# A change to a kernel

A Trainium2 kernel in raw Bass. Each change is traced through the code before it is run; then its result is given, and at the end why.

## The inputs

From the reference program:

~~~python
D_MODEL = 1024
BATCH = 1
SEQ = 256
DEPTH = 2
N_A_LAYERS = DEPTH // 2
N_B_LAYERS = DEPTH - N_A_LAYERS
N_DENSE = (DEPTH + 1) // 2
N_MOE = DEPTH // 2
RMS_EPS = 1e-6
A_HEADS = 4
A_INNER = D_MODEL
A_HEAD_DIM = A_INNER // A_HEADS
A_CONV = 4
A_CHUNK = 64
B_HEADS = 16
B_HEAD_DIM = D_MODEL // B_HEADS
B_KV_GROUPS = 4
B_REP = B_HEADS // B_KV_GROUPS
CMP_LEN = 32
CMP_STRIDE = 16
CMP_HIDDEN = 256
SEL_BLOCK = 64
SEL_TOPN = 16
WINDOW = 512
NSA_Q_BLOCK = 32
FORCED_SCORE = 1e4
FFN_DENSE = 2816
N_EXPERTS = 8
TOP_K = 2
FFN_EXPERT = 3584
FFN_TOKEN_BLOCK = 128
kernel_name = "yoco_mlstm_nsa_moe_block"
_drawn_inputs = setup_inputs
def setup_inputs(seed: int = 0) -> dict:
    key = jax.random.key(seed)
    ks = jax.random.split(key, 24)
    f32 = jnp.float32
    def nrm(k, shape, s):
        return jax.random.normal(k, shape, f32) * s
    D = D_MODEL
    HD = B_HEADS * B_HEAD_DIM
    GD = B_KV_GROUPS * B_HEAD_DIM
    i_bias = nrm(ks[4], (N_A_LAYERS, A_HEADS), 0.1)
    f_bias = jnp.linspace(3.0, 6.0, A_HEADS, dtype=f32)[None, :] + nrm(ks[5], (N_A_LAYERS, A_HEADS), 0.1)
    return {
        "x": nrm(ks[0], (BATCH, SEQ, D), 1.0),
        "norm_mix": 1.0 + nrm(ks[1], (DEPTH, D), 0.02),
        "norm_ffn": 1.0 + nrm(ks[2], (DEPTH, D), 0.02),
        "a_w_in": nrm(ks[3], (N_A_LAYERS, D, 4 * A_INNER + 2 * A_HEADS), D ** -0.5),
        "a_b_gate": jnp.concatenate([i_bias, f_bias], axis=-1),
        "a_conv": nrm(ks[6], (N_A_LAYERS, A_CONV, 2 * A_INNER), A_CONV ** -0.5),
        "a_norm_h": 1.0 + nrm(ks[7], (N_A_LAYERS, A_INNER), 0.02),
        "a_w_out": nrm(ks[8], (N_A_LAYERS, A_INNER, D), A_INNER ** -0.5),
        "norm_kv": 1.0 + nrm(ks[9], (D,), 0.02),
        "b_w_kv": nrm(ks[10], (D, 6 * GD), D ** -0.5),
        "b_cmp_pos": nrm(ks[11], (CMP_LEN, 2, B_HEAD_DIM), 0.02),
        "b_cmp_w1": nrm(ks[12], (2, CMP_LEN * B_HEAD_DIM, CMP_HIDDEN), (CMP_LEN * B_HEAD_DIM) ** -0.5),
        "b_cmp_w2": nrm(ks[13], (2, CMP_HIDDEN, B_HEAD_DIM), CMP_HIDDEN ** -0.5),
        "b_w_q": nrm(ks[14], (N_B_LAYERS, D, HD + 3 * B_HEADS), D ** -0.5),
        "b_b_gate": nrm(ks[15], (N_B_LAYERS, 3 * B_HEADS), 0.02),
        "b_w_out": nrm(ks[16], (N_B_LAYERS, HD, D), HD ** -0.5),
        "f_w_gu": nrm(ks[17], (N_DENSE, D, 2 * FFN_DENSE), D ** -0.5),
        "f_w_down": nrm(ks[18], (N_DENSE, FFN_DENSE, D), FFN_DENSE ** -0.5),
        "m_router": nrm(ks[19], (N_MOE, D, N_EXPERTS), D ** -0.5),
        "m_w_gu": nrm(ks[20], (N_MOE, N_EXPERTS, D, 2 * FFN_EXPERT), D ** -0.5),
        "m_w_down": nrm(ks[21], (N_MOE, N_EXPERTS, FFN_EXPERT, D), FFN_EXPERT ** -0.5),
        "norm_final": 1.0 + nrm(ks[22], (D,), 0.02),
    }
def setup_inputs(seed=0):
    import zlib
    import numpy as np
    out = dict(_drawn_inputs(seed))
    spreads = {}
    factors = {'norm_kv': 2.724, 'b_cmp_pos': 3.321, 'b_b_gate': 5.025, 'norm_final': 2.824}
    for name, (base, spread) in spreads.items():
        noise = np.random.default_rng([zlib.crc32(name.encode()), seed]).standard_normal(out[name].shape)
        drawn = base * np.exp(spread * noise) if base else spread * noise
        out[name] = __import__('jax').numpy.asarray(drawn.astype(out[name].dtype))
    for name, factor in factors.items():
        out[name] = (out[name] * factor).astype(out[name].dtype)
    return out
~~~

## The kernel

This version passes the check below. Parts that the changes do not touch are left out, as marked.

~~~python
import concourse.bass as bass
from concourse import mybir
from contextlib import ExitStack
P = 128
D, T = 1024, 256
NT, KD = T // P, D // P
HA, DA = 4, 256
HB, DB, G, R = 16, 64, 4, 4
NC_, CL, CS = 15, 32, 16
CH = 256
FD, NE, FE = 2816, 8, 3584
EPS = 1e-6
NEG = -1e30
ORDER = [(t, g) for half in (0, 2) for t in (1, 0) for g in (half, half + 1)]
FIRST_T = ORDER[0][0]
SLOT = 2048
RAW, EXTRA, SPLIT = 8, 3, 4
RING = RAW + EXTRA
UP_SLOTS, DOWN_SLOTS = 28, 14
JOB_SLOTS = UP_SLOTS + DOWN_SLOTS
PAIRS, PAIRS_MAX = NE // 2, NE // 2 + 4
CAP_B = 64
COLS = 2 * PAIRS_MAX + 2
# ... lines 24 to 29 stand in the diff
C_CONV = C_GAIN + 56
C_BIF = C_CONV + 64
C_BG = C_BIF + 2
C_POS = C_BG + 48
C_W2 = C_POS + 32
C_WS = C_W2 + 256
WS = 72
C_END = C_WS + KD * WS
def trunk(nc, x, packed, wts, moe, norm_ffn1, norm_final, out):
    F32, FR, I32 = mybir.dt.float32, mybir.dt.float32r, mybir.dt.int32
    ALU, ACT, AX = mybir.AluOpType, mybir.ActivationFunctionType, mybir.AxisListType
    ctx = ExitStack()
    ctx.enter_context(nc.allow_non_contiguous_dma("weights"))
    edge = [(nc.sbuf_base + 31) // 32 * 32]
    def sb(name, shape, dt=F32, at=None):
        size = 4
        for n in shape[1:]:
            size *= n
        if at is None:
            at = edge[0]
            edge[0] = (at + size + 31) // 32 * 32
        return nc.alloc_sbuf_tensor_at(name, list(shape), dt, offset=at), at
    raw, raw_at = sb("raw", [P, RAW, SLOT])
    w_hi, _ = sb("w_hi", [P, SPLIT, SLOT], FR)
    w_lo, _ = sb("w_lo", [P, RAW, SLOT], FR, raw_at)
    xs, _ = sb("xs", [P, NT, D])
    xn, xn_at = sb("xn", [P, NT, D])
    ht_hi, ht_at = sb("ht_hi", [P, KD, T], FR)
    ht_lo, _ = sb("ht_lo", [P, KD, T], FR)
    at_hi, a0 = sb("at_hi", [P, 22 * T], FR)
    at_lo, _ = sb("at_lo", [P, 22 * T], FR)
    arena_end = edge[0]
# ... lines 62 to 141 left out
    B = [ctx.enter_context(nc.psum_tensor(f"bank{i}", [P, 512], F32)) for i in range(8)]
# ... lines 143 to 165 left out
    s_g, s_silu, s_u, s_mul = sem("gate_half"), sem("silu_done"), sem("up_half"), sem("act_done")
    s_tp, s_tph, s_tpl = sem("act_transposed"), sem("at_hi_ready"), sem("at_lo_ready")
    s_kva, s_kvd = sem("kv_copied_act"), sem("kv_copied_dve")
    s_xf, s_xch = sem("blocks_ready"), sem("blocks_hi")
    s_hid, s_hidt, s_hidc = sem("hidden_ready"), sem("hidden_transposed"), sem("hidden_t_copied")
    s_w2, s_kc = sem("compressed"), sem("compressed_copied")
    s_qc = sem("q_copied")
    s_ng, s_ngb, s_nge = sem("nsa_gates"), sem("nsa_gates_biased"), sem("nsa_gates_exp")
    s_cs, s_cb, s_ce, s_cp = sem("cmp_scores"), sem("cmp_biased"), sem("cmp_exp"), sem("cmp_probs")
    s_ct, s_ctc = sem("cmp_transposed"), sem("cmp_t_copied")
    s_as, s_ab, s_ae = sem("att_scores"), sem("att_biased"), sem("att_exp")
    s_cf, s_sca, s_scd = sem("coefficients_ready"), sem("att_scaled_act"), sem("att_scaled_dve")
    s_at, s_atc, s_av = sem("att_transposed"), sem("att_t_copied"), sem("att_out")
    s_aoh, s_aol = sem("att_out_hi"), sem("att_out_lo")
    s_hgx = sem("gained")
    s_lg, s_le, s_lex = sem("logits"), sem("logits_shifted"), sem("logits_exp")
    s_lgt, s_lgc = sem("logits_turned"), sem("logits_copied")
    s_selm, s_rank, s_tab = sem("chosen"), sem("ranked"), sem("jobs_ready")
    s_sel, s_gs, s_sgc = sem("one_hot"), sem("places"), sem("places_copied")
    s_ga, s_gr, s_gt = sem("gathered"), sem("gathered_copied"), sem("gathered_transposed")
    s_gah, s_gal = sem("gathered_hi"), sem("gathered_lo")
    s_gc, s_gates = sem("place_gates_copied"), sem("token_gates_ready")
    s_gab, s_grb, s_gtb, s_gb = sem("b_gathered"), sem("b_gathered_copied"), sem("b_gathered_transposed"), sem("b_rows_ready")
    s_bsilu, s_bact = sem("b_silu_done"), sem("b_act_done")
    s_bt, s_bat = sem("b_act_transposed"), sem("b_at_ready")
    s_yh, s_yl, s_yb, s_scat, s_fin = sem("y_hi_ready"), sem("y_lo_ready"), sem("b_y_ready"), sem("scattered"), sem("final_ready")
    QK0, V0, O0, WO0 = 0, 8, 12, 16
    FF0, DN0, KV0, W10, VV0, BO0, N0 = 20, 42, 53, 59, 65, 67, 71
    Q_SLOT = (57, 58, 63, 64)
    def job_slot(e, s):
        return moe[e, s, :, :].rearrange("e p n -> p (e n)")
    def splits_before(n):
# ... lines 198 to 205 stand in the diff
        r = max((n - N0 - UP_SLOTS) // (2 * JOB_SLOTS), 0)
        return splits_before(n) + r * (-JOB_SLOTS % SPLIT)
    def hi_free(n):
        p = n - 1
        while not is_split(p) or hi_order(p) > hi_order(n) - SPLIT:
            p -= 1
        return p + 1
    def hi_freed(i, n):
        if isinstance(i, int):
            return hi_free(n + i * (2 * JOB_SLOTS))
        return i * (2 * JOB_SLOTS) + (hi_free(n + 4 * JOB_SLOTS) - 4 * JOB_SLOTS)
    TURNS = [n % RAW for n in range(N0 - RAW, N0 - 4)] + [RAW, RAW + 1] + [n % RAW for n in range(N0 - 4, N0)] + [RAW + 2]
    EXTRA_FREE = (VV0 + 2, VV0 + 2, N0)
    ROUND = 2 * JOB_SLOTS
    def buffer(n):
        if n < N0:
            return n % RAW
        r = max((n - N0 - UP_SLOTS) // ROUND, 0)
        return TURNS[(n - N0 + r * (-ROUND % RING)) % RING]
    N_TABLE = N0 + UP_SLOTS + 5 * ROUND
    load_count, load_after, last_in = [], [], {}
    for n in range(N_TABLE):
        b = buffer(n)
        before = last_in.get(b)
        load_after.append(before + 1 if before is not None else EXTRA_FREE[b - RAW] if b >= RAW else 0)
        load_count.append(16 if before is None else load_count[before] + 16)
        last_in[b] = n
    def landing(i, n):
        if isinstance(i, int):
            return load_count[n + i * ROUND]
        step = load_count[n + 3 * ROUND] - load_count[n + 2 * ROUND]
        return i * step + (load_count[n + 2 * ROUND] - 2 * step)
    def freed(i, n):
        if isinstance(i, int):
            return load_after[n + i * ROUND]
        return i * ROUND + (load_after[n + 2 * ROUND] - 2 * ROUND)
    def slot_raw(n):
        b = buffer(n)
        return raw[:, b, :] if b < RAW else more[b - RAW][:, :]
    def slot_lo(n):
        b = buffer(n)
        return w_lo[:, b, :] if b < RAW else more_lo[b - RAW][:, :]
    def weights(buf, n, b):
        at = w_hi[:, hi_order(n) % SPLIT, :] if buf is w_hi else slot_raw(n) if buf is raw else slot_lo(n)
        return at.rearrange("p (a b) -> p a b", b=b)
    def head(n):
        t, g = ORDER[n // R]
        return t, R * g + n % R
    def cmp_tile(i):
        return FIRST_T if i == 0 else 1 - FIRST_T
    def conv_bank(s, b):
        return B[s % 3][:, b * 256:b * 256 + 256] if s else B[6 + b][:, 0:256]
    def num_banks(h):
        return (B[4], B[5]) if h == HA - 1 else (B[6], B[7])
    def tile_ready(engine, sem_, c, t, n):
        if t == 0:
            engine.wait_ge(sem_, c + 1)
# ... lines 263 to 273 stand in the diff
    @block.sync
    def _(sp):
        def load(n, src, i=0):
            if n >= RAW:
                sp.wait_ge(s_used, freed(i, n))
            sp.dma_start(slot_raw(n), src).then_inc(landed[buffer(n)], 16)
        sp.dma_start(xs[:, 0, :], x[0, 0:P, :]).then_inc(s_x[0], 16)
        sp.dma_start(xs[:, 1, :], x[0, P:T, :]).then_inc(s_x[1], 16)
        for n in range(N0):
            load(n, wts[n, :, :])
            if n == 0:
                sp.dma_start(pk[:], packed).then_inc(s_pk, 16)
        for s in range(UP_SLOTS):
            load(N0 + s, job_slot(slice(0, 1), s))
        sp.wait_ge(s_tab, 1)
# ... lines 289 to 301 stand in the diff
            e_b = expert(i * 2 + 2)
            phase_loads(i, N0 + UP_SLOTS, e_b, expert(i * 2 + 1))
            phase_loads(i, N0 + UP_SLOTS + JOB_SLOTS, expert(i * 2 + 3), e_b)
        for i in range(PAIRS - 2):
            round_loads(i)
        with sp.Fori(PAIRS - 2, rounds) as i:
            round_loads(i)
        e_b = expert(rounds * 2 + 2)
        phase_loads(rounds, N0 + UP_SLOTS, e_b, expert(rounds * 2 + 1))
        phase_loads(rounds, N0 + UP_SLOTS + JOB_SLOTS, None, e_b)
        sp.wait_ge(s_used, rounds * (2 * JOB_SLOTS) + (N0 + UP_SLOTS + JOB_SLOTS))
        sp.dma_start(gfb[:], norm_final.partition_broadcast(P).rearrange("p a d -> p (a d)")).then_inc(s_gfb, 16)
        for n in range(4):
            t, half = divmod(n, 2)
            w = slice(half * 512, half * 512 + 512)
            sp.wait_ge(s_fin, n + 1)
            sp.dma_start(out[0, t * P:(t + 1) * P, w], xn[:, t, w]).then_inc(s_out, 16)
        sp.wait_ge(s_out, 16 * 4)
    @block.gpsimd
    def _(pool):
        n = [0]
        g = nc.gpsimd
        def step(ins):
            n[0] += 1
            ins.then_inc(s_pc, 1)
            pool.wait_ge(s_pc, n[0])
        step(g.memset(ident[:], 0.0))
        step(g.affine_select(out=ident[:], in_=ident[:], compare_op=ALU.not_equal, fill=1.0, base=0,
                             pattern=[[-1, P]], channel_multiplier=1))
        step(g.memset(consts[:, 0:1], -0.5))
        step(g.memset(consts[:, 1:2], 1.0))
# ... lines 333 to 400 left out
    def _(act):
# ... lines 402 to 458 left out
        for s in range(8):
            split_to(s + AHEAD)
# ... lines 461 to 469 left out
        split_to(V0 + AHEAD)
# ... lines 471 to 475 left out
        for c in range(2):
            split_to(V0 + 2 * c + 1 + AHEAD)
# ... lines 478 to 496 left out
        for h in range(HA):
            if h == 3:
                head_out(3)
            split_to(O0 + h + AHEAD)
# ... lines 501 to 504 left out
        split_to(WO0 + AHEAD - 1)
# ... lines 506 to 521 left out
        for c in range(6):
            n = FF0 + 4 * c
            width = 512 if c < 5 else 256
            split_to(n + (1 if c < 5 else 0) + AHEAD)
# ... lines 526 to 533 left out
            split_to(n + (3 if c < 5 else 1) + AHEAD)
        dense_high(5)
        split_to(KV0 - 1 + AHEAD)
# ... lines 537 to 539 left out
        for i in range(4):
            split_to(KV0 + i + AHEAD)
# ... lines 542 to 554 left out
        def q_copied(i):
            split_to(Q_SLOT[i] + AHEAD)
# ... lines 557 to 561 left out
        for c in range(2):
            split_to(W10 + 2 * c + 1 + AHEAD)
# ... lines 564 to 613 left out
        for n in range(2 * HB):
            first = sc[:, n % SC, 0:P * (head(n)[0] + 1)]
            act.wait_ge(s_cf, n + 1)
            a(first, first, ACT.Copy, scale=coef[:, 0, n:n + 1]).then_inc(s_sca, 1)
# ... lines 618 to 652 left out
        def gathered_rows(h, bank, a_job):
            act.wait_ge(s_ga, a_job * 2 + (h + 1))
            a(rows_g[:, h * 512:(h + 1) * 512], bank[:, :], ACT.Copy).then_inc(s_gr, 1)
        def gathered_high(h, bank, a_job):
            act.wait_ge(s_gt, a_job * 2 + (h + 1))
            a(ht_hi[:, 2 * h:2 * h + 2, :].rearrange("p k (o t) -> p (k o) t", o=2),
              bank[:, :].rearrange("p (k t) -> p k t", k=4), ACT.Copy).then_inc(s_gah, 1)
# ... lines 660 to 670 left out
        for h in range(2):
            gathered_rows(h, B[h], 0)
        for h in range(2):
            gathered_high(h, B[4 + h], 0)
        places_copied(0, 0)
        def phase(i, first, up, up_plus, down, gather, gather_job):
            paired = up is not None and down is not None
            length = (UP_SLOTS if up is not None else 0) + (DOWN_SLOTS if down is not None else 0)
            nxt = [TURN]
            def split(m):
                while nxt[0] <= min(m, length - 1 + (TURN if gather is not None else 0)):
                    n = first + nxt[0]
                    if is_split(n):
                        act.wait_ge(landed[buffer(n)], landing(i, n))
                        act.wait_ge(s_used, hi_freed(i, n))
                        a(w_hi[:, hi_order(n) % SPLIT, :], slot_raw(n), ACT.Copy).then_inc(s_hi, 1)
                    nxt[0] += 1
            def used(m):
                act.wait_ge(s_used, i * (2 * JOB_SLOTS) + (first + m + 1))
            def high_a(c, plus):
                act.wait_ge(s_tp, (i + plus) * 7 + (11 + c + 1))
                a(at_hi[:, 4 * c * P:(4 * c + 4) * P], B[4 + c % 2][:, :], ACT.Copy).then_inc(s_tph, 1)
            def silu_b(c):
                if c >= 2:
                    act.wait_ge(s_bact, i * 7 + (c - 1))
                a(sgb[:, c % 2, :], B[0][:, 0:256], ACT.Silu).then_inc(s_bsilu, 1)
            def turned_b(c):
                act.wait_ge(s_bt, i * 7 + (c + 1))
                src = B[4 + c % 2][:, 0:256].rearrange("p (b o t) -> p o b t", b=2, o=2)
                a(at_b[:, 4 * c:4 * c + 4, :].rearrange("p (o b) t -> p o b t", o=2), src, ACT.Copy).then_inc(s_bat, 1)
            for m in range(DOWN_SLOTS):
                c, h = divmod(m, 2)
                if up is None:
                    if m == 0:
# ... lines 705 to 731 stand in the diff
                    if up == 0 and m == gather + 3:
# ... lines 733 to 744 stand in the diff
                    for h in range(2):
                        if h == 0:
                            act.wait_ge(s_y, i + (9 + 1))
                        else:
                            used(length - 1)
                        a(y_hi[:, h * 512:(h + 1) * 512], B[2 + h][:, :], ACT.Copy, scale=gcol[:, 0:1]).then_inc(s_yh, 1)
                else:
                    used(length - 1)
                    a(y_b[:], B[0 if up is None else 2][:, :], ACT.Copy, scale=gcol[:, 1:2]).then_inc(s_yb, 1)
            if up is not None:
                split(length - 1 + TURN)
        phase(0, N0, 0, 0, None, 3, 1)
        act.wait_ge(s_tab, 1)
        rounds = act.value_load(tab[0:1, 0:1], min_val=PAIRS - 1, max_val=PAIRS_MAX - 1)
        def both_phases(i):
            phase(i, N0 + UP_SLOTS, 1, 0, 0, 3, i * 2 + 2)
            phase(i, N0 + UP_SLOTS + JOB_SLOTS, 0, 1, 1, 3, i * 2 + 3)
        for i in range(PAIRS - 2):
            both_phases(i)
        with act.Fori(PAIRS - 2, rounds) as i:
            both_phases(i)
        phase(rounds, N0 + UP_SLOTS, 1, 0, 0, None, None)
        phase(rounds, N0 + UP_SLOTS + JOB_SLOTS, None, 0, 1, None, None)
        for n in range(4):
            t, half = divmod(n, 2)
            w = slice(half * 512, half * 512 + 512)
            act.wait_ge(s_xu, rounds * 8 + (17 + n))
            a(junk[:, t, w], xs[:, t, w], ACT.Square, scale=D ** -0.5,
              accum_out=stats[:, 56 + 2 * t + half:57 + 2 * t + half]).then_inc(s_sq, 1)
    @block.vector
    def _(dve):
# ... lines 776 to 818 left out
        def residual(stage, banks, last_slot, parts=range(4)):
            for n in parts:
                b = banks[n]
                t, half = divmod(n, 2)
# ... lines 823 to 830 left out
        first = slice(0, SLOT // 2), slice(SLOT // 2, SLOT)
        v.tensor_tensor(w_lo[:, 0, first[0]], raw[:, 0, first[0]], w_hi[:, 0, first[0]].bitcast(F32), ALU.subtract).then_inc(s_half0, 1)
        ht_low(0, 0, pairs=(0, 1))
        v.tensor_tensor(w_lo[:, 0, first[1]], raw[:, 0, first[1]], w_hi[:, 0, first[1]].bitcast(F32), ALU.subtract).then_inc(s_lo, 1)
# ... lines 835 to 854 left out
        for s in range(8):
            split_to(s + AHEAD)
# ... lines 857 to 875 left out
        split_to(V0 + AHEAD - 1)
# ... lines 877 to 881 left out
        split_to(O0 + AHEAD - 1)
# ... lines 883 to 900 left out
        for h in range(HA):
            if h + 1 < HA:
                weighted(h + 1)
            if h < 3:
                split_to(O0 + h + AHEAD)
# ... lines 906 to 936 left out
        for c in range(6):
            n = FF0 + 4 * c
            width = 512 if c < 5 else 256
            split_to(n + (1 if c < 5 else 0) + AHEAD)
            if c:
                dense_low(c - 1)
            split_to(n + (3 if c < 5 else 1) + AHEAD)
# ... lines 944 to 951 left out
        split_to(KV0 - 2 + AHEAD)
# ... lines 953 to 956 left out
        def token_blocks():
            for c in range(2):
# ... lines 959 to 961 left out
                for g in range(G):
                    src = ct[:, c, g, :]
                    blocks = bass.AP(src.tensor, src.offset, [list(src.ap[0]), [2, 16], [CS, NC_]])
# ... lines 965 to 972 left out
        for i in range(4):
            split_to(KV0 + i + AHEAD)
# ... lines 975 to 986 left out
        split_to(Q_SLOT[2] + AHEAD)
# ... lines 988 to 1033 left out
        def head_scale(n):
# ... lines 1035 to 1041 left out
            last = sc[:, n % SC, lk:2 * lk]
            v.tensor_scalar(last, last, coef[:, 1, n:n + 1], None, ALU.mult).then_inc(s_scd, 1)
# ... lines 1044 to 1131 left out
        def ids(first, n):
            return iot[:, first:first + n].rearrange("p (k o) -> p k o", o=1).broadcast_to([P, n, NE])
        def spread(table, src, first, n, cols):
            pick = picks[:, first:first + n, :].rearrange("p (o k) e -> p o k e", o=1).broadcast_to([P, NT, n, NE])
# ... lines 1136 to 1139 left out
        def job_tables(part):
# ... lines 1141 to 1149 left out
            elif part == 1:
# ... lines 1151 to 1154 left out
            elif part == 2:
                step(v.tensor_tensor(above, above, tie, ALU.add))
                step(v.tensor_reduce(order, above, AX.X, ALU.add))
            elif part == 3:
# ... lines 1159 to 1163 left out
            elif part == 4:
# ... lines 1165 to 1168 left out
            elif part == 5:
                step(v.tensor_tensor(over, cnt, cap, ALU.is_gt))
                step(v.tensor_tensor_scan(rank, ones[:, 0:NE], over, 0.0, ALU.mult, ALU.add))
            elif part == 6:
# ... lines 1173 to 1176 left out
            elif part == 7:
# ... lines 1178 to 1186 left out
            elif part == 8:
# ... lines 1188 to 1190 left out
            elif part == 9:
                spread(gatej, r[9], 1, NE - 1, early)
            elif part == 10:
# ... lines 1194 to 1199 left out
        def gathered_low(h, bank, n):
            dve.wait_ge(s_gah, n * 2 + (h + 1))
            v.tensor_tensor(ht_lo[:, 2 * h:2 * h + 2, :].rearrange("p k t -> p (k t)"), bank[:, :],
                            ht_hi[:, 2 * h:2 * h + 2, :].rearrange("p k t -> p (k t)").bitcast(F32),
                            ALU.subtract).then_inc(s_gal, 1)
        for part in range(6):
            job_tables(part)
        for h in range(2):
            gathered_low(h, B[4 + h], 0)
        split_to(N0 - 1 + TURN)
        def phase(i, first, up, up_plus, down, gather, gather_job):
            paired = up is not None and down is not None
            length = (UP_SLOTS if up is not None else 0) + (DOWN_SLOTS if down is not None else 0)
            nxt = [TURN]
            def split(m):
                while nxt[0] <= min(m, length - 1 + (TURN if gather is not None else 0)):
                    n = first + nxt[0]
                    if is_split(n):
                        dve.wait_ge(s_hi, i * JOB_SLOTS + (splits_before(n) + 1))
                        v.tensor_tensor(slot_lo(n), slot_raw(n), w_hi[:, hi_order(n) % SPLIT, :].bitcast(F32),
                                        ALU.subtract).then_inc(s_lo, 1)
                    nxt[0] += 1
            def low_a(c, plus):
                dve.wait_ge(s_tph, (i + plus) * 7 + (11 + c + 1))
                dst = slice(4 * c * P, (4 * c + 4) * P)
                v.tensor_tensor(at_lo[:, dst], B[4 + c % 2][:, :], at_hi[:, dst].bitcast(F32), ALU.subtract).then_inc(s_tpl, 1)
            def product_a(c):
                dve.wait_ge(s_used, i * (2 * JOB_SLOTS) + (first + up_slot(c, 1, 1, paired) + 1))
                dve.wait_ge(s_silu, (i + up_plus) * 7 + (12 + c + 1))
                dve.wait_ge(s_tp, (i + up_plus) * 7 + (11 + c))
                v.tensor_tensor(av[:, 0, :], sg[:, 0, :], B[1][:, :], ALU.mult).then_inc(s_mul, 1)
            def product_b(c):
                dve.wait_ge(s_used, i * (2 * JOB_SLOTS) + (first + up_slot(c, 1, 1, paired) + 1))
                dve.wait_ge(s_bsilu, i * 7 + (c + 1))
                if c >= 2:
                    dve.wait_ge(s_bt, i * 7 + (c - 1))
                v.tensor_tensor(avb[:, c % 2, :], sgb[:, c % 2, :], B[1][:, 0:256], ALU.mult).then_inc(s_bact, 1)
            for m in range(DOWN_SLOTS):
                c, h = divmod(m, 2)
# ... lines 1239 to 1257 stand in the diff
                    job_tables(7 + 2 * m)
                if gather is not None:
                    if m == gather:
# ... lines 1261 to 1270 stand in the diff
                    for h in range(2):
                        dve.wait_ge(s_yh, i * 2 + (h + 1))
                        v.scalar_tensor_tensor(y_lo[:, h * 512:(h + 1) * 512], B[2 + h][:, :], gcol[:, 0:1],
                                               y_hi[:, h * 512:(h + 1) * 512].bitcast(F32), ALU.mult, ALU.subtract).then_inc(s_yl, 1)
                    split(length - 1 + TURN)
                for n, bank in enumerate(scatter_banks(gather is None)):
                    t, half = divmod(n, 2)
                    dve.wait_ge(s_scat, i * 8 + (4 * down + n + 1))
                    dve.wait_ge(s_xu, i * 8 + (4 * down + 9 + n))
                    xv = xs[:, t, half * 512:(half + 1) * 512]
                    v.tensor_tensor(xv, xv, B[bank][:, :], ALU.add).then_inc(s_xu, 1)
                    if up is not None:
                        split(length - 1 + min(AHEAD + n, TURN))
            if up is not None:
                split(length - 1 + TURN)
        phase(0, N0, 0, 0, None, 3, 1)
        dve.wait_ge(s_tab, 1)
        rounds = dve.value_load(tab[0:1, 0:1], min_val=PAIRS - 1, max_val=PAIRS_MAX - 1)
        def both_phases(i):
            phase(i, N0 + UP_SLOTS, 1, 0, 0, 3, i * 2 + 2)
            phase(i, N0 + UP_SLOTS + JOB_SLOTS, 0, 1, 1, 3, i * 2 + 3)
        for i in range(PAIRS - 2):
            both_phases(i)
        with dve.Fori(PAIRS - 2, rounds) as i:
            both_phases(i)
        phase(rounds, N0 + UP_SLOTS, 1, 0, 0, None, None)
        phase(rounds, N0 + UP_SLOTS + JOB_SLOTS, None, 0, 1, None, None)
        dve.wait_ge(s_gfb, 16)
        for t in range(NT):
            inv = stats[:, 18 + t:19 + t]
            dve.wait_ge(s_rstd, 4 * NT + t + 1)
# ... lines 1302 to 1305 left out
    def _(pe):
        mm = nc.tensor.matmul
        def mm3(out_, sh, sl, mh, ml, first, last):
            mm(out_, sh, mh, start=first, stop=False)
            mm(out_, sh, ml, start=False, stop=False)
            return mm(out_, sl, mh, start=False, stop=last)
        def wait_slot(n, i=None):
            pe.wait_ge(s_lo, (n if i is None else i * JOB_SLOTS + n) + 1)
# ... lines 1314 to 1344 left out
        def features(n, bank, fresh=None, hi=ht_hi, lo=ht_lo):
# ... lines 1346 to 1354 left out
        def wide(n, b, banks, kt0, nkt, first, last, sem_, hi=hth, lo=htl, fresh=None):
            wait_slot(n)
            for t in range(NT):
                for k in range(nkt):
                    if t == 0:
                        fresh_k(fresh, kt0 + k)
                    ins = mm3(B[banks[t]][:, 0:b], hi(kt0 + k, t), lo(kt0 + k, t), weights(w_hi, n, b)[:, k, :],
                              weights(w_lo, n, b)[:, k, :], first and k == 0, last and k == nkt - 1)
                if last and t == 0:
                    ins.then_inc(sem_, 1)
            ins.then_inc(s_used, 1)
        def down(n, banks, kt0, first, last, hi=hth, lo=htl, fresh=None):
            wait_slot(n)
            fresh_k(fresh, kt0, 2)
            for t in range(NT):
                for half in range(2):
                    for k in range(2):
                        w = slice(half * 512, half * 512 + 512)
                        ins = mm3(B[banks[2 * t + half]][:, :], hi(kt0 + k, t), lo(kt0 + k, t),
                                  weights(w_hi, n, 1024)[:, k, w], weights(w_lo, n, 1024)[:, k, w],
                                  first and k == 0, last and k == 1)
                    if last and 2 * t + half < 3:
                        ins.then_inc(s_y, 1)
            ins.then_inc(s_used, 1)
        def down_two(n, banks, kt0, first, last, turns, fresh=None):
            for t in range(NT):
                for half in range(2):
                    for s in range(2):
# ... lines 1383 to 1387 left out
                        for k in range(2):
                            kt = kt0 + 2 * s + k
                            ins = mm3(B[banks[2 * t + half]][:, :], hth(kt, t), htl(kt, t),
                                      weights(w_hi, n + s, 1024)[:, k, w], weights(w_lo, n + s, 1024)[:, k, w],
                                      first and s == 0 and k == 0, last and s == 1 and k == 1)
                        if t == 1 and half == 1:
                            ins.then_inc(s_used, 1)
                        elif last and s == 1:
# ... lines 1396 to 1398 left out
        def small_features(bank, fresh=None):
# ... lines 1400 to 1453 left out
        def numerator(h):
# ... lines 1455 to 1458 left out
            elif h < 3:
# ... lines 1460 to 1468 left out
        for h in range(HA):
            if h == 2:
                pe.wait_ge(s_vc, 4)
            c, half = divmod(h, 2)
# ... lines 1473 to 1483 left out
        def first_gates():
            for t in range(NT):
                for half in range(2):
# ... lines 1487 to 1494 left out
                    elif half == 1:
# ... lines 1496 to 1509 left out
        for c in range(6):
# ... lines 1511 to 1515 left out
            elif c < 5:
# ... lines 1517 to 1534 left out
        for k in range(11):
            pe.wait_ge(s_tpl, min(k + 1, 11))
            down(DN0 + k, (0, 1, 2, 3), 2 * k, k == 0, k == 10, ath, atl)
# ... lines 1538 to 1621 left out
        def group_part(grp, j):
# ... lines 1623 to 1630 left out
            if j < 2 * (t + 1):
                b, k = divmod(j, t + 1)
# ... lines 1633 to 1662 left out
        for k in range(2):
            heads_ready(k)
            down(BO0 + k, (0, 1, 2, 7), 2 * k, k == 0, False)
# ... lines 1666 to 1693 left out
        def gather(h, bank, job, first=False):
            pe.wait_ge(s_sel, job * 2 + 2)
            for t in range(NT):
                if first:
# ... lines 1698 to 1707 left out
        def places(job):
            for t in range(NT):
                mm(B[6][:, 2 * P:2 * P + 1], sel_oh[:, t, :], gatej[:, t, column(job)], start=t == 0, stop=t == 1)
            for t in range(NT):
                ins = nc.tensor.transpose(B[6][:, t * P:(t + 1) * P], sel_oh[:, t, :], ident[:])
            ins.then_inc(s_gs, 1)
# ... lines 1714 to 1718 left out
        def gather_bt(bank, b_job):
            pe.wait_ge(s_grb, b_job + 1)
            for k in range(4):
                ins = nc.tensor.transpose(bank[:, k * P:(k + 1) * P], rows_b[:, k * P:(k + 1) * P], ident[:])
            ins.then_inc(s_gtb, 1)
        def wait_split(i, n):
            pe.wait_ge(s_lo, i * JOB_SLOTS + (splits_before(n) + 1))
        def wait_raw(i, n):
            pe.wait_ge(landed[buffer(n)], landing(i, n))
        def gu(i, n, s, bank, kind):
            half = s % 2
            if kind == 0:
                wait_split(i, n)
                for k in range(4):
                    kk = 4 * half + k
                    block = slice((kk % 2) * P, (kk % 2) * P + P)
                    ins = mm3(bank[:, :], ht_hi[:, kk // 2, block], ht_lo[:, kk // 2, block], weights(w_hi, n, 512)[:, k, :],
                              weights(w_lo, n, 512)[:, k, :], kk == 0, kk == 7)
            else:
                wait_raw(i, n)
                for k in range(4):
                    kk = 4 * half + k
                    for side in range(2):
                        ins = mm(bank[64 * side:64 * side + 64, 0:256], xb[:, kk, :],
                                 weights(raw, n, 512)[:, k, 256 * side:256 * side + 256], start=kk == 0, stop=kk == 7)
            ins.then_inc(s_used, 1)
        def down_part(i, n, d, kind, to=2):
            if kind == 0:
                wait_split(i, n)
                pe.wait_ge(s_tpl, i * 7 + (11 + d // 2 + 1))
                for half in range(2):
                    for k in range(2):
                        kk = 2 * d + k
                        block, w = slice(kk * P, (kk + 1) * P), slice(half * 512, half * 512 + 512)
                        ins = mm3(B[to + half][:, :], at_hi[:, block], at_lo[:, block], weights(w_hi, n, 1024)[:, k, w],
                                  weights(w_lo, n, 1024)[:, k, w], d == 0 and k == 0, d == 13 and k == 1)
                    if d == 13 and half == 0:
                        ins.then_inc(s_y, 1)
            else:
                wait_raw(i, n)
                pe.wait_ge(s_bat, i * 7 + (d // 2 + 1))
                for k in range(2):
                    for side in range(2):
                        ins = mm(B[to][64 * side:64 * side + 64, :], at_b[:, 2 * d + k, :],
                                 weights(raw, n, 1024)[:, k, 512 * side:512 * side + 512],
                                 start=d == 0 and k == 0, stop=d == 13 and k == 1)
            ins.then_inc(s_used, 1)
        for h in range(2):
            gather(h, B[h], 0, True)
        for h in range(2):
            gather_t(h, B[4 + h], 0)
        pe.wait_ge(s_gates, 1)
        places(0)
        pe.wait_ge(s_gal, 1)
        gu(0, N0, 0, B[0], 0)
        pe.wait_ge(s_gal, 2)
        gu(0, N0 + 1, 1, B[0], 0)
        def phase(i, first, up, up_plus, down, gather_at, gather_job, following):
            paired = up is not None and down is not None
            length = (UP_SLOTS if up is not None else 0) + (DOWN_SLOTS if down is not None else 0)
            def turned(c, plus):
                pe.wait_ge(s_mul, (i + plus) * 7 + (12 + c + 1))
                if c >= 2:
                    pe.wait_ge(s_tpl, (i + plus) * 7 + (11 + c - 1))
                elif down == 1:
                    pe.wait_ge(s_bat, i * 7 + 7)
                for j in range(4):
                    ins = nc.tensor.transpose(B[4 + c % 2][:, j * P:(j + 1) * P], av[:, 0, j * P:(j + 1) * P], ident[:])
                ins.then_inc(s_tp, 1)
            def turned_b(c):
                pe.wait_ge(s_bact, i * 7 + (c + 1))
                if c >= 2:
                    pe.wait_ge(s_bat, i * 7 + (c - 1))
                else:
                    pe.wait_ge(s_tpl, i * 7 + (11 + 7))
# ... lines 1794 to 1841 stand in the diff
                pe.wait_ge(s_bsilu, i * 7 + 7)
                for d in range(2):
                    down_part(i, first + length + down_slot(d, False), d, 1, 0)
            elif following is not None:
                if up == 0:
                    pe.wait_ge(s_gb, i + (up_plus + 1))
                    pe.wait_ge(s_silu, (i + up_plus) * 7 + (12 + 7))
                else:
                    pe.wait_ge(s_gal, (i + 1) * 2 + 2)
                    pe.wait_ge(s_bsilu, i * 7 + 7)
                for u in range(2):
                    gu(i, first + length + u, u, B[0], following)
            if down is None:
                return
            if up == 0:
                pe.wait_ge(s_mul, (i + up_plus) * 7 + (12 + 7))
                pe.wait_ge(s_tpl, (i + up_plus) * 7 + (11 + 6))
            elif up == 1:
                pe.wait_ge(s_bact, i * 7 + 7)
                pe.wait_ge(s_bat, i * 7 + 6)
            if up is None:
                pe.wait_ge(s_xu, i * 8 + 16)
            if paired:
                pe.wait_ge(s_sgc, i * 2 + (down + 2))
            if down == 1:
                pe.wait_ge(s_yb, i + 1)
            for n, b in enumerate(scatter_banks(gather_at is None)):
                t, half = divmod(n, 2)
                if down == 0:
                    pe.wait_ge(s_yl, i * 2 + (half + 1))
                    sel = selt[:, 0, t * P:(t + 1) * P]
# ... lines 1873 to 1880 left out
        def both_phases(i):
            phase(i, N0 + UP_SLOTS, 1, 0, 0, 3, i * 2 + 2, 0)
            phase(i, N0 + UP_SLOTS + JOB_SLOTS, 0, 1, 1, 3, i * 2 + 3, 1)
# ... lines 1884 to 1887 left out
        phase(rounds, N0 + UP_SLOTS, 1, 0, 0, None, None, "last")
        phase(rounds, N0 + UP_SLOTS + JOB_SLOTS, None, 0, 1, None, None, None)
    ctx.close()
def kernel(**inputs):
# ... lines 1892 to 1918 left out
    def gated(gu, dn, width):
        out = []
        for c in range(width // 512):
            out += [gu[:, k:k + 4, base + c * 512:base + (c + 1) * 512] for base in (0, width) for k in (0, 4)]
        if width % 512:
            out += [gu[:, :, base + width - 256:base + width] for base in (0, width)]
# ... lines 1925 to 1941 left out
    moe = np.empty((NE, JOB_SLOTS, P, SLOT), np.float32)
# ... lines 1943 to 1954 left out
~~~

## The check

Each version is built for the chip and then run in the instruction-level simulator with its race detector on. The run must end, and the outputs must be finite and agree with the reference within bounds. A version can fail by a data race, a semaphore race, a deadlock, NaN or inf, wrong values, a read of memory that it has not written, or a refusal by the build. The simulator fills memory that was never written with NaN and refuses most reads of bytes that still belong to an earlier tile.

## Change 1, to the kernel above

~~~diff
--- before.py
+++ after.py
@@ -24,6 +24,7 @@
 XW = 2 * 16 * G * NC_ + 12
 XM = G * NC_ + 12
 AHEAD = 3
+MOE_AHEAD = 5
 SC = 4
 TURN = 4
 C_GAIN = 0
@@ -198,8 +199,8 @@
         r, m = divmod(n - N0 - UP_SLOTS, 2 * JOB_SLOTS)
         if r < 0:
             return n
-        d = max(m - JOB_SLOTS, 0)
-        return N0 + UP_SLOTS + r * JOB_SLOTS + min(m, JOB_SLOTS) // 3 + 2 * (d // 3) + d % 3
+        b, d = min(m, JOB_SLOTS), max(m - JOB_SLOTS, 0)
+        return N0 + UP_SLOTS + r * JOB_SLOTS + 2 * (b // 6) + max(b % 6 - 4, 0) + 4 * (d // 6) + min(d % 6, 4)
     def is_split(n):
         return splits_before(n + 1) > splits_before(n)
     def hi_order(n):
@@ -263,11 +264,11 @@
         else:
             engine.wait_ge(s_used, n + 1)
     def up_slot(c, h, u, paired):
-        return (3 if paired else 2) * (2 * c + h) + u
+        return (6 if paired else 4) * c + 2 * h + u
     def column(job):
         return slice(job, job + 1) if isinstance(job, int) else bass.ds(job, 1)
     def down_slot(d, paired):
-        return 3 * d + 2 if paired else d
+        return 6 * (d // 2) + 4 + d % 2 if paired else d
     def scatter_banks(late):
         return (6, 7, 5, 2) if late else (6, 7, 1, 5)
     block = ctx.enter_context(nc.Block())
@@ -289,13 +290,14 @@
         rounds = sp.value_load(tab[0:1, 0:1], min_val=PAIRS - 1, max_val=PAIRS_MAX - 1)
         def phase_loads(i, first, up, down):
             n = first
-            for d in range(DOWN_SLOTS):
+            for c in range(DOWN_SLOTS // 2):
                 if up is not None:
-                    for u in range(2):
-                        load(n, job_slot(bass.ds(up, 1), 2 * d + u), i)
+                    for u in range(4):
+                        load(n, job_slot(bass.ds(up, 1), 4 * c + u), i)
                         n += 1
-                load(n, job_slot(bass.ds(down, 1), UP_SLOTS + d), i)
-                n += 1
+                for d in (2 * c, 2 * c + 1):
+                    load(n, job_slot(bass.ds(down, 1), UP_SLOTS + d), i)
+                    n += 1
         def expert(col):
             return sp.value_load(tab[0:1, column(col)], min_val=0, max_val=NE - 1)
         def round_loads(i):
@@ -705,27 +707,23 @@
                         turned_b(6)
                     continue
                 last = up_slot(c, h, 1, paired)
+                split(min(last + MOE_AHEAD, length + 1))
                 if up == 0 and h == 0:
-                    split(last + AHEAD)
                     used(last)
                     act.wait_ge(s_mul, (i + up_plus) * 7 + (12 + c))
                     a(sg[:, 0, :], B[0][:, :], ACT.Silu).then_inc(s_silu, 1)
                     if c:
                         high_a(c - 1, up_plus)
                 elif up == 0:
-                    split(last + AHEAD)
                     if c == 0 and down == 1:
                         turned_b(6)
                 elif h == 0:
-                    split(last + AHEAD)
-                    if c == 0:
-                        high_a(6, 0)
                     used(last)
                     silu_b(c)
-                    if c:
-                        turned_b(c - 1)
+                elif c:
+                    turned_b(c - 1)
                 else:
-                    split(last + AHEAD)
+                    high_a(6, 0)
                 if m == 3 and down is not None:
                     places_copied(i * 2 + (down + 1), up)
                 if gather is not None:
@@ -733,12 +731,10 @@
                         rows_b_copied(B[7], i + up_plus)
                     if up == 0 and m == gather + 5:
                         gathered_b(B[7], i + up_plus)
-                    if up == 1 and m in (gather + 3, gather + 4):
-                        gathered_rows(m - gather - 3, B[7], i + 1)
-                    if up == 1 and m in (gather + 5, gather + 7):
-                        gathered_high((m - gather - 5) // 2, B[7], i + 1)
-            if up is not None:
-                split(length - 1 + AHEAD)
+                    if up == 1 and m in (gather + 3, gather + 5):
+                        gathered_rows((m - gather - 3) // 2, B[7], i + 1)
+                    if up == 1 and m in (gather + 7, gather + 9):
+                        gathered_high((m - gather - 7) // 2, B[7], i + 1)
             if down is not None:
                 act.wait_ge(s_gc, i * 2 + (down + 1))
                 if down == 0:
@@ -1239,19 +1235,15 @@
                 if up is None:
                     continue
                 last = up_slot(c, h, 1, paired)
+                split(min(last + MOE_AHEAD, length + 1))
                 if up == 0 and h == 0:
-                    split(last + AHEAD)
                     if c:
                         low_a(c - 1, up_plus)
                 elif up == 0:
-                    split(last + AHEAD)
                     product_a(c)
-                elif h == 0:
-                    split(last + AHEAD)
+                elif h == 1:
                     if c == 0:
                         low_a(6, 0)
-                else:
-                    split(last + AHEAD)
                     product_b(c)
                 if down is None and m < 3:
                     job_tables(6 + 2 * m)
@@ -1261,10 +1253,8 @@
                         if down is not None:
                             dve.wait_ge(s_gs, i * 2 + (down + 2))
                         one_hot(column(gather_job), P if up else CAP_B)
-                    if m in (gather + 5, gather + 7) and up == 1:
-                        gathered_low((m - gather - 5) // 2, B[7], i + 1)
-            if up is not None:
-                split(length - 1 + AHEAD)
+                    if m in (gather + 7, gather + 9) and up == 1:
+                        gathered_low((m - gather - 7) // 2, B[7], i + 1)
             if down is not None:
                 if down == 0:
                     dve.wait_ge(s_gc, i * 2 + 1)
@@ -1794,48 +1784,55 @@
                 for b in range(2):
                     ins = nc.tensor.transpose(B[4 + c % 2][:, b * P:(b + 1) * P], avb[:, c % 2, b * P:(b + 1) * P], ident[:])
                 ins.then_inc(s_bt, 1)
-            for m in range(DOWN_SLOTS):
-                c, h = divmod(m, 2)
-                if up is not None:
-                    if m == 1 and down is not None:
+            for c in range(DOWN_SLOTS // 2):
+                if up is None:
+                    if c == 0:
+                        turned_b(6)
+                    else:
+                        for d in (2 * c, 2 * c + 1):
+                            down_part(i, first + d, d, 1, 0)
+                    continue
+                for h in range(2):
+                    if c == 0 and h == 1 and down is not None:
                         pe.wait_ge(s_xu, i * 8 + (4 * down + 11))
-                    if m == 2 and down is not None:
+                    if c == 1 and h == 0 and down is not None:
                         pe.wait_ge(s_xu, i * 8 + (4 * down + 12))
                     if c and up == 0:
                         pe.wait_ge(s_mul if h else s_silu, (i + up_plus) * 7 + (12 + c))
                     elif c:
                         pe.wait_ge(s_bact if h else s_bsilu, i * 7 + c)
-                    for u in range(2):
-                        if m:
-                            gu(i, first + up_slot(c, h, u, paired), 2 * m + u, B[h], up)
-                    if h == 0 and c and up == 0:
+                    if c or h:
+                        for u in range(2):
+                            gu(i, first + up_slot(c, h, u, paired), 2 * h + u, B[h], up)
+                    if c and h == 0 and up == 0:
                         turned(c - 1, up_plus)
-                    if m == 0 and up == 1:
-                        turned(6, 0)
-                    if h == 0 and c and up == 1:
-                        turned_b(c - 1)
-                if m == 0 and down == 1:
+                    if c == 1 and h == 0 and up == 0 and paired:
+                        places(i * 2 + (down + 1))
+                if up == 0 and c == 0 and paired:
                     turned_b(6)
-                if up is None and m >= 2:
-                    down_part(i, first + down_slot(m, paired), m, down, 0)
-                elif paired:
-                    down_part(i, first + down_slot(m, paired), m, down)
-                if m == 2 and paired:
+                if up == 0 and gather_at is not None and c == 3:
+                    gather_bt(B[7], i + up_plus)
+                if up == 1 and c == 0:
+                    turned(6, 0)
+                if up == 1 and c:
+                    turned_b(c - 1)
+                if up == 1 and c == 1:
                     places(i * 2 + (down + 1))
+                if paired:
+                    for d in (2 * c, 2 * c + 1):
+                        down_part(i, first + down_slot(d, paired), d, down)
                 if gather_at is not None:
-                    if up == 0 and m == gather_at + 2:
+                    if up == 0 and c == 2:
                         gather_b(B[7], gather_job)
-                    if up == 0 and m == gather_at + 4:
-                        gather_bt(B[7], i + up_plus)
-                    if up == 1 and m == gather_at + 2:
+                    if up == 1 and c == 2:
                         gather(0, B[7], gather_job)
-                    if up == 1 and m == gather_at + 3:
+                    if up == 1 and c == 3:
                         pe.wait_ge(s_gr, i * 2 + 3)
                         gather(1, B[7], gather_job)
-                    if up == 1 and m == gather_at + 4:
+                    if up == 1 and c == 4:
                         pe.wait_ge(s_gr, i * 2 + 4)
                         gather_t(0, B[7], i + 1)
-                    if up == 1 and m == gather_at + 6:
+                    if up == 1 and c == 5:
                         pe.wait_ge(s_gal, i * 2 + 3)
                         gather_t(1, B[7], i + 1)
             if following == "last":
~~~

### Trace

1. Hunks, in order.
- Constant `MOE_AHEAD = 5`.
- `splits_before`: period 3 becomes period 6; feeds `s_hi`/`s_lo` counts and `w_hi` places.
- `up_slot`, `down_slot`: slots within a phase.
- `phase_loads`: order on the ring of 11 buffers.
- ACT phase: split depth, `high_a(6, 0)` and `turned_b` moved, `gathered_rows`/`gathered_high` at other m, late `split(length - 1 + AHEAD)` removed.
- DVE phase: the same for `low_a`, `product_b`, `gathered_low`.
- PE phase: loop over c, two downs after four ups; `turned`, `turned_b`, `places`, gathers moved (B[4] to B[7]).

2. Do the indices agree? Paired chunk c: ups at 6c..6c+3, downs at 6c+4, 6c+5. `up_slot` gives 6c+2h+u; `down_slot(2c)` gives 6c+4, `down_slot(2c+1)` 6c+5. `phase_loads` loads `4 * c + u`, then d = 2c, 2c+1: the same order. Job slots keep 4c+2h+u, and `half = s % 2` is u for both the old `2 * m + u` and the new `2 * h + u`. PE uses ascending slots, so `s_used` stays a prefix count. With `up` None it loads d to slot d, which PE reads as `first + d`.

3. Does `splits_before` mark the right slots? First half (down is A): b%6 of 4 and 5 add one each; b=42 gives 14. Second half (up is A): d%6 of 0..3; d=42 gives 28. The sum 42 equals JOB_SLOTS, so `i * JOB_SLOTS` in the waits holds. At m=42, b=42 and d=0 join without a jump. `hi_order` adds 2 per round, so slots 4 and 5 of a new round wait for slots 38 and 39 of the previous phase, already used by PE.

4. Phase 0: can split depth 5 against `SPLIT` 4 lock? At m=2c, `last + 5` is 4c+6, whose place needs slot 4c+2 used, before `silu(c)`. PE reaches 4c+2 after slots 4c, 4c+1, `turned(c-1)` and `s_mul` of product c-1; none needs silu(c). Product c-1 on DVE (m=2c-1) comes after split 4c+4, which needs slot 4c used, and that needs silu(c-1), issued at m=2c-2. Trip c=0: splits 4, 5, 6 need slots 0, 1, 2; slots 0 and 1 precede the phase, and slot 2 has no wait but its split. At m=1 split 8 needs slot 4 used, which needs silu(0), already issued. At c=6 the limit 29 names raw slots beyond 27, which are skipped. No cycle.

5. Second paired phase (up A, down B). At m=2c the limit is 6c+6, needing slot 6c used: PE needs silu(c-1) and split 6c, which was done at m=2c-2 (limit 6c). At m=2c+1 the limit is 6c+8, needing slot 6c+2, gated by product c-1, already past on DVE. `product_a(c)` needs `turned(c-1)`, issued after gu h=0 of c. The downs need `landed` and `s_bat` c+1, given in the previous phase; c=6's comes from `turned_b(6)` at PE c=0 and ACT m=1. ACT's split 8 before it needs slot 2, issued by PE before `turned_b(6)`. This closes.

6. First paired phase (up B, down A). ACT m=0 splits 4 and 5, then `silu_b(0)` on B[0]. PE c=0: slots 2, 3, then `turned(6, 0)`, then the downs, waiting `s_tpl` i*7+12, already reached. ACT m=1 runs `high_a(6, 0)`; DVE m=1 runs `low_a(6, 0)` then `product_b(0)`. PE c=1 needs `s_bsilu` 1 and `s_bact` 1, and neither depends on later PE work. Does `turned_b(0)` overwrite B[4] while DVE reads it? Its branch `pe.wait_ge(s_tpl, i * 7 + (11 + 7))` is met only by `low_a(6, 0)`. Middle trip c=4: PE `turned_b(3)` needs product_b(3) (m=7) and `s_bat` 2; ACT copies it at m=9. Last: m=13 `turned_b(5)` follows PE c=6; `turned_b(6)` is in the next phase.

7. Is anything lost with the removed `split(length - 1 + AHEAD)`? At m=13, last=39 and the limit is min(44, 43)=43, so slots 42 and 43 are split, the two that PE's `following` gu reads. Their places come from slots 34 and 35, used at c=5. The remaining 44 and 45 come at `split(length - 1 + TURN)`, needing 40 and 41. The next phase starts at nxt=4, so none is skipped or doubled. The last rounds cap at length-1=41.

8. Gather in the first phase, B[7]. PE gather(0) at end of c=2 waits `s_sel`; DVE `one_hot` at m=3 waits `s_gs` from `places` at c=1, which precedes. ACT rows 0 at m=6; PE gather(1) at c=3 waits `s_gr` 2i+3; rows 1 at m=8; `gather_t(0)` at c=4 waits 2i+4; high/low 0 at m=10 with h=(10-10)//2=0; PE c=5 waits `s_gal` 2i+3, then `gather_t(1)`; high/low 1 at m=12. The `following` branch waits `s_gal` (i+1)*2+2 before the scatter touches B[7]. Every overwrite has its wait.

9. Gather in the second phase: `gather_b` at c=2, rows at ACT m=6, `gather_bt` at c=3 waits `s_grb`, `gathered_b` at m=8, and `following` waits `s_gb`. `places` at c=1, h=0 sits after the `s_xu` wait 4*down+12, so B[6] from the last scatter has been read, and ACT copies it at m=3. The later scatter waits `s_sgc`.

10. PSUM neighbours. B[1] at c=0, h=1 is behind `s_xu` 4*down+11 (the third scatter bank); B[5] is behind 4*down+12. The Trainium skill says that two engines in one bank and quadrant collide, so each bank needs a wait. `turned(0)` into B[4] waits `s_bat` i*7+7 after ACT's `turned_b(6)`; B[2]/B[3] are guarded by `s_yl`/`s_yb` before the scatter that precedes the next phase's downs.

11. Reused SBUF. `silu_b(0)` now precedes `high_a(6, 0)`: is `sgb[:, 0]` still read by product_b(6) of the prior round? ACT waited `s_bt` for `turned_b(6)`, which waited `s_bact` 7, so the read is done. `av` in product_a(0) waits `s_tp` (i+up_plus)*7+11, which is `turned(6, 0)`.

12. Loads. At a round's start the ring advances by an extra 4, so slot F needs F-7 used and F+5 needs F-2. ACT's furthest split there is F+5, after those uses. Within a round, limit 6c+8 needs 6c-3, of chunk c-1. `load_after` comes from the table and does not depend on the kind of slot.

13. Weighing: the riskiest new access is the deeper split of `w_hi` ahead of silu and product; `act.wait_ge(s_used, hi_freed(i, n))` orders it, and the trips in steps 4 to 7 show it is always reachable. Left-out helpers (`one_hot`, `gather_t`, `places_copied`) keep their text and their counts. No fault was found; a pass is expected.

Verdict before the run: it passes the check (chance of passing: 87 in 100).

### Result

The version failed with a data race.

~~~text
PsumBankConflict: PSUM bank conflict (core 0): PE WRITE(bank1) and the earlier DVE READ(bank1) both use PSUM bank 1, partitions 0-31, and nothing orders them: the earlier instruction is DVE instruction #607 and engine PE is only synchronized with DVE instructions through #605.
Prior Instruction I-6093 : DVE TensorTensor wait:S[act_transposed]>=17 out=[dt.float32@av_59_set:[[1024, 128], [1, 512]]] in=[dt.float32@sg_58_set:[[1024, 128], [1, 512]], dt.float32@bank1_set:[[512, 128], [1, 512]]] op=AluOpType.mult  update:S[act_done]++1
Current Instruction I-10637 :  PE Matmult wait:S[landed5]>=192 out=[dt.float32@bank1_set:[[512, 64], [1, 256]]] in=[dt.float32@raw_49_set+10240:[[16384, 128], [1, 256]], dt.float32@xb_119_set:[[512, 128], [1, 64]]] start_tensor_calc=True stop_tensor_calc=False tile_size=(128, 64) tile_position=(0, 0) 
~~~

## Trying a fix

The earlier instruction, DVE #607, reads bank1 and waits `act_transposed` >= 17: it is `product_a(6)` of phase 0, where 11 + c = 17. The current one is a PE kind 1 matmul into bank1, from `gu` at c = 0, h = 1 of the first paired phase. Its guard, `s_xu` >= 11, predates phase 0: the final waits put the count at 12 before the first MoE scatter, and phase 0 has none. The old loop ran `turned(6, 0)` at m = 0, whose wait `s_mul` >= 19 covers the read. The change's `if up == 1 and c == 0:` places it after the h = 1 matmuls, and step 10 trusted `s_xu`. Later rounds pass the `s_mul` wait before the preceding scatter. The repair must supply that wait before bank1 is written; adding it there keeps the new order.

~~~diff
--- before.py
+++ after.py
@@ -1794,4 +1794,6 @@
                     continue
                 for h in range(2):
+                    if c == 0 and h == 1 and up == 1:
+                        pe.wait_ge(s_mul, i * 7 + (12 + 7))
                     if c == 0 and h == 1 and down is not None:
                         pe.wait_ge(s_xu, i * 8 + (4 * down + 11))
~~~

The wait names the increment carried by `product_a(6)`, so its read of bank1 ends before PE writes there. `turned(6, 0)` awaits the same count a few instructions later. No lock follows: the product needs slot 27, `silu(6)` and `turned(5)`, all issued in phase 0. In later rounds the count is already reached. The mirrored phase passes `s_bact` 7 before its scatter. The remaining risk is a second fault hidden in left-out helpers or deeper splits. Chance of passing: 86 in 100.

The patched version passed the check.

The pass confirms that the added `s_mul` wait orders the reported pair, and in this run the check met no second fault; the patched version was not run on a chip. It cures the fault, since the increment rides on the reading product, and adds no further order: only slots 2 and 3 give up their overlap with that read. The `following` branch with `up == 0` could take the wait instead, holding back `B[0]` as well.

## Why change 1 failed

The rule is from the Trainium skill's PSUM page: a PE write and a DVE read of one bank and quadrant must be ordered. Before the change only the position of `turned(6, 0)` supplied that order. Neither the `landed` wait, which covers the load of the weights, nor the `following` branch's wait on `s_silu` covers the read. A chip is exposed too: the skill gives `PSUM_COLLISION` and wrong read data if the accesses overlap (not run).

The trace in hindsight. Step 10 went wrong: "B[1] at c=0, h=1 is behind `s_xu` 4*down+11 (the third scatter bank)". It took the wait as proof that `B[1]` was free, without putting in i=0, down=0 or asking who last used the bank. The phase before is `phase(0, N0, 0, 0, None, 3, 1)` on DVE, which scatters nothing, so no scatter count can speak for its last reader of the bank.

Step 6 wrote down the fatal order, "slots 2, 3, then `turned(6, 0)`", and asked about `B[4]` but not about the bank that slots 2 and 3 write. A list of the waits inside `turned` that used to precede that `gu` would have shown the lost one. Step 13's claim that no fault was found falls with this. The index, split and ring counts in steps 2 to 5 and 12 were not at fault: the patched version keeps them and passes.

To carry over. When a call is moved later on an engine's queue, list the waits inside it and check which accesses they guarded by position. Evaluate each remaining wait at the first trip, where the count may already be met by earlier work.
